# A change to a kernel

A Trainium2 kernel in raw Bass. Each change is traced through the code before it is run; then its result is given, and at the end why.

## The inputs

From the reference program:

~~~python
D_MODEL = 1024
BATCH = 1
SEQ = 256
DEPTH = 2
CHUNK = 64
N_HEADS = 16
HEAD_DIM = 64
IDX_HEADS = 8
IDX_DIM = 64
TOPK_MAX = 256
A_QBLOCK = 64
B_QBLOCK = 128
ROPE_THETA = 10000.0
D_FF = 2816
N_EXPERTS = 8
TOP_K = 2
RMS_EPS = 1e-6
kernel_name = "yoco_dsa_fox_moe_trunk"
_drawn_inputs = setup_inputs
def setup_inputs(seed: int = 0) -> dict:
    key = jax.random.key(seed)
    ks = jax.random.split(key, 20)
    n_a = DEPTH // 2
    n_b = DEPTH - n_a
    n_dense = (DEPTH + 1) // 2
    n_moe = DEPTH // 2
    hd = N_HEADS * HEAD_DIM
    a_in_width = 3 * hd + IDX_HEADS * IDX_DIM + IDX_DIM + IDX_HEADS
    out_scale = (2.0 * DEPTH) ** -0.5
    def w(k, shape, fan_in, extra=1.0):
        return jax.random.normal(k, shape, jnp.float32) * (fan_in ** -0.5) * extra
    def gain(k, shape):
        return 1.0 + 0.02 * jax.random.normal(k, shape, jnp.float32)
    return {
        "x": jax.random.normal(ks[0], (BATCH, SEQ, D_MODEL), jnp.float32),
        "a_norm": gain(ks[1], (n_a, D_MODEL)),
        "a_w_in": w(ks[2], (n_a, D_MODEL, a_in_width), D_MODEL),
        "a_w_out": w(ks[3], (n_a, hd, D_MODEL), hd, out_scale),
        "kv_norm": gain(ks[4], (D_MODEL,)),
        "w_kv": w(ks[5], (D_MODEL, 2 * hd + N_HEADS), D_MODEL),
        "b_f": 3.0 + 0.5 * jax.random.normal(ks[6], (N_HEADS,), jnp.float32),
        "b_norm": gain(ks[7], (n_b, D_MODEL)),
        "b_w_q": w(ks[8], (n_b, D_MODEL, hd), D_MODEL),
        "b_w_out": w(ks[9], (n_b, hd, D_MODEL), hd, out_scale),
        "ffn_norm": gain(ks[10], (DEPTH, D_MODEL)),
        "dense_w_gate_up": w(ks[11], (n_dense, D_MODEL, 2 * D_FF), D_MODEL),
        "dense_w_down": w(ks[12], (n_dense, D_FF, D_MODEL), D_FF, out_scale),
        "moe_router": w(ks[13], (n_moe, D_MODEL, N_EXPERTS), D_MODEL),
        "moe_w_gate_up": w(ks[14], (n_moe, N_EXPERTS, D_MODEL, 2 * D_FF), D_MODEL),
        "moe_w_down": w(ks[15], (n_moe, N_EXPERTS, D_FF, D_MODEL), D_FF, out_scale),
        "final_norm": gain(ks[16], (D_MODEL,)),
    }
def setup_inputs(seed=0):
    import zlib
    import numpy as np
    out = dict(_drawn_inputs(seed))
    spreads = {}
    factors = {'kv_norm': 3.601, 'b_norm': 8.0, 'final_norm': 2.862}
    for name, (base, spread) in spreads.items():
        noise = np.random.default_rng([zlib.crc32(name.encode()), seed]).standard_normal(out[name].shape)
        drawn = base * np.exp(spread * noise) if base else spread * noise
        out[name] = __import__('jax').numpy.asarray(drawn.astype(out[name].dtype))
    for name, factor in factors.items():
        out[name] = (out[name] * factor).astype(out[name].dtype)
    return out
~~~

## The kernel

This version passes the check below. Parts that the changes do not touch are left out, as marked.

~~~python
from contextlib import ExitStack
import numpy as np
import concourse.bass as bass
from concourse import mybir
F32 = mybir.dt.float32
F32R = mybir.dt.float32r
I32 = mybir.dt.int32
ALU = mybir.AluOpType
ACT = mybir.ActivationFunctionType
AX_X = mybir.AxisListType.X
P = 128
SEQ = 256
D = 1024
HEADS = 16
HD = 64
IDX_HEADS = 8
F = 2816
EXPERTS = 8
CHUNK = 64
TOPK = 64
EPS = 1e-6
T = SEQ // P
KC = D // P
FB = F // 256
HALF = 512
UNIT = 4 * HALF
A_TAIL = HD + IDX_HEADS
LOG = P + SEQ
BLOCKS = [
# ... lines 30 to 32 left out
    ("copy_q", 0), ("copy_q", 1),
    ("res", 0), ("res", 1),
    ("router", 0),
# ... lines 36 to 41 stand in the diff
    return before + (FFN_UNITS if b >= 10 else 0)
# ... lines 43 to 53 stand in the diff
    for b, (kind, _) in enumerate(BLOCKS):
        if kind in WIDTH and first_unit(b) == u:
            return KC * WIDTH[kind]
# ... lines 57 to 59 left out
def down_unit(b, blocks=FB):
# ... lines 61 to 68 left out
    def __init__(self, sem, n=0):
        self.sem, self.n = sem, n
    def by(self, instruction, k=1):
# ... lines 72 to 74 left out
def trunk(nc, x, pre_stream, moe_stream, gain_cols, final_norm, b_f, consts, out):
    with ExitStack() as ctx:
        def sb(name, shape, dt=F32):
            return ctx.enter_context(nc.sbuf_tensor(name, shape, dt))
        def sem(name):
            return ctx.enter_context(nc.semaphore(name))
# ... lines 81 to 88 left out
        xhat = sb("xhat", [P, T, D])
        scratch = sb("scratch", [P, 2304])
        cst = sb("cst", [P, 5 * P + LOG + 4 * HD])
        score = sb("score", [P, LOG])
        masks = sb("masks", [P, LOG])
        gains = sb("gains", [P, 5 * KC])
        bf_rows = sb("bf_rows", [P, HEADS])
        small = sb("small", [P, 480])
        flag = sb("flag", [P, 1], I32)
# ... lines 98 to 108 stand in the diff
        prob = scratch[:, 2 * LOG:4 * LOG].rearrange("p (b n) -> p b n", b=2)
        probT = scratch[:, 4 * LOG:6 * LOG].rearrange("p (b n) -> p b n", b=2)
        silu = scratch[:, 0:512].rearrange("p (b n) -> p b n", b=2)
        hid = scratch[:, 512:1024].rearrange("p (b n) -> p b n", b=2)
# ... lines 113 to 116 left out
        ident = cst[:, 0:P]
# ... lines 118 to 122 left out
        cos = cst[:, 5 * P + LOG:5 * P + LOG + 2 * HD].rearrange("p (t n) -> p t n", t=T)
        sin = cst[:, 5 * P + LOG + 2 * HD:5 * P + LOG + 4 * HD].rearrange("p (t n) -> p t n", t=T)
        neg_fT = sb("neg_fT", [P, SEQ])
# ... lines 126 to 130 left out
        ssq, ms, std, rstd = part(10), part(10), part(10), part(10)
        wi = part(16).rearrange("p (t n) -> p t n", t=T)
        top8 = part(16).rearrange("p (t n) -> p t n", t=T)
        row_max, neg_max, row_sum, row_inv, full_max = part(32), part(32), part(32), part(32), part(32)
        fz = part(32).rearrange("p (t n) -> p t n", t=T)
        fa, fe, fl, lf = part(32), part(32), part(32), part(32)
        f_tok = part(32).rearrange("p (t n) -> p t n", t=T)
        r_in = row_max[:, 0:28].rearrange("p (t n) -> p t n", t=T)
# ... lines 139 to 143 left out
        gate = fe[:, 0:16].rearrange("p (t n) -> p t n", t=T)
        slot = fl[:, 0:16].rearrange("p (t n) -> p t n", t=T)
# ... lines 146 to 152 stand in the diff
        spread_turned, spread_hi, spread_lo = sem("spread_turned"), sem("spread_hi"), sem("spread_lo")
        tile0_done, evict_dve, evict_act = sem("tile0_done"), sem("evict_dve"), sem("evict_act")
        rope_cos, rope_done, block_turned, turned_out = sem("rope_cos"), sem("rope_done"), sem("block_turned"), sem("turned_out")
        index_key_copy = sem("index_key_copy")
        index_done, relu_done, score_step = sem("index_done"), sem("relu_done"), sem("score_step")
        mask_made = sem("mask_made")
# ... lines 159 to 165 stand in the diff
        route_step, route_exp, route_cum = sem("route_step"), sem("route_exp"), sem("route_cum")
        pick_made, gathered, token_hi, token_lo = sem("pick_made"), sem("gathered"), sem("token_hi"), sem("token_lo")
        gate_picked, scattered = sem("gate_picked"), sem("scattered")
        shifted = sem("shifted")
        h_final, gain_landed, out_made, stored = sem("h_final"), sem("gain_landed"), sem("out_made"), sem("stored")
# ... lines 171 to 183 left out
        for kind, _ in BLOCKS:
            for t in range(T):
# ... lines 186 to 188 left out
                else:
                    n_dve += 1
                    block_evict.append((evict_dve, n_dve))
# ... lines 192 to 197 stand in the diff
            return T * ROPING.index(b) + t + 1
        def evict_of(b, t):
            return block_evict[T * b + t]
        def bank_of(b, t):
            return (b % 2) * 2 + t
        def block_ready(eng, b, t):
            if t == 0:
                eng.wait_ge(tile0_done, b + 1)
            else:
# ... lines 207 to 209 left out
        def units_of(b):
            n = 1 if BLOCKS[b][0] in WIDTH else 2
            return range(first_unit(b), first_unit(b) + n)
# ... lines 213 to 218 stand in the diff
                s, _ = raw_slot(u)
                src = pre_stream[u, :, 0:words] if u < PRE else moe_stream[u - PRE, :, :]
                sp.dma_start(raw_at(s, words), src).then_inc(landed[s], 16)
# ... lines 222 to 232 stand in the diff
                load(u)
            for m in range(RING):
                if m < RING_PRE:
                    split_done(max(v for v in range(PRE) if v % RING_PRE == m) + 1)
                elif m == RING_PRE:
                    sp.wait_ge(pv_done, 2 * HEADS)
                load(PRE + m)
            def stream(first, last, back):
                with sp.Fori(first, last) as j:
                    for s in range(RING):
                        split_done(j * RING + (PRE - RING + s + 1))
                        sp.dma_start(raw_at(s, UNIT), moe_stream[j * RING + (s - back)]).then_inc(landed[s], 16)
# ... lines 245 to 255 left out
        def _(act):
            def hi(u):
                s, n = raw_slot(u)
                words = words_of(u)
                act.wait_ge(landed[s], 16 * n)
                if u >= SPLIT:
                    act.wait_ge(used, u - (SPLIT - 1))
                nc.scalar.activation(w_hi[:, u % SPLIT, 0:words], raw_at(s, words), ACT.Copy).then_inc(hi_made, 1)
            def norm(n):
                for t in range(T):
                    nc.scalar.activation(xhat[:, t, :], h[:, t, :], ACT.Square,
                                         accum_out=ssq[:, 2 * n + t:2 * n + t + 1]).then_inc(squares, 1)
# ... lines 268 to 280 stand in the diff
            def turn_out(b):
                kind, c = BLOCKS[b]
                for t in range(T):
# ... lines 284 to 310 stand in the diff
                        use(u)
                    if b - 1 in bs and b - 1 in TURNING:
                        turn_out(b - 1)
                    after_block(b)
                    if b == 3:
                        for i in range(IDX_HEADS):
                            act.wait_ge(index_done, i + 1)
                            if i >= 2:
                                act.wait_ge(score_step, 2 * (i - 1))
                            nc.scalar.activation(relu[:, i % 2, :], ps[:, 6 + i % 2, 0:LOG], ACT.Relu).then_inc(relu_done, 1)
# ... lines 321 to 327 stand in the diff
                        if n >= 2:
                            act.wait_ge(probs_turned, g - 1)
                        for t, cols in ((0, slice(0, P)), (1, slice(P, LOG))):
# ... lines 331 to 354 stand in the diff
                if b >= 1:
# ... lines 356 to 358 left out
                    nc.scalar.activation(hid_hi[:, (b - 1) % 2, :, :],
                                         ps[:, 6 + (b - 1) % 2, :].rearrange("p (c n) -> p c n", c=2),
                                         ACT.Copy).then_inc(hid_hi_made, 1)
                if b < FB:
                    use(DENSE_U + gate_up_unit(b, 1))
                    for t in range(T):
                        if t == 0:
                            act.wait_ge(gu_tile0, b + 1)
                        else:
# ... lines 368 to 392 stand in the diff
                nc.scalar.activation(r_exp[:, t, :], r_in[:, t, 0:EXPERTS], ACT.Exp, bias=r_neg[:, t:t + 1]).then_inc(route_exp, 1)
            def hi_moe(it, m):
# ... lines 395 to 398 left out
                nc.scalar.activation(w_hi[:, (PRE + m) % SPLIT, :], raw_at(s, UNIT), ACT.Copy).then_inc(hi_made, 1)
# ... lines 400 to 464 left out
        def _(dve):
            def lo(u):
                words = words_of(u)
                s, _ = raw_slot(u)
                n = dve_part(words)
                dve.wait_ge(hi_made, u + 1)
                nc.vector.tensor_tensor(w_lo[:, u % SPLIT, 0:n], raw_at(s, n), w_hi[:, u % SPLIT, 0:n].bitcast(F32),
                                        ALU.subtract).then_inc(lo_made_dve, 1)
            def norm(n):
                c = 2 * n
                dve.wait_ge(squares, 2 * (n + 1))
                nc.vector.tensor_scalar(ms[:, c:c + 2], ssq[:, c:c + 2], 1.0 / D, EPS, ALU.mult, ALU.add).then_inc(mean_made, 1)
# ... lines 477 to 490 stand in the diff
                        if g is None:
                            ins = nc.vector.tensor_tensor(x_lo[:, c, :], src, hi_part, ALU.subtract)
                        else:
                            ins = nc.vector.scalar_tensor_tensor(x_lo[:, c, :], src, gains[:, g * KC + c:g * KC + c + 1],
                                                                 hi_part, ALU.mult, ALU.subtract)
                        ins.then_inc(spread_lo, 1)
            f_steps = Count(f_step)
            def rope(b):
                kind, _ = BLOCKS[b]
                heads = 1 if kind == "tail_a" else 8
                for t in range(T):
                    block_ready(dve, b, t)
                    if t == 0 and b - 1 in TURNING:
                        dve.wait_ge(block_turned, turn_no(b - 1, T - 1))
# ... lines 505 to 538 stand in the diff
                if b in ROPING:
                    rope(b)
                elif kind == "res":
                    for t in range(T):
                        block_ready(dve, b, t)
                        cols = h[:, t, c * HALF:(c + 1) * HALF]
                        nc.vector.tensor_tensor(cols, ps[:, bank_of(b, t), :], cols, ALU.add).then_inc(evict_dve, 1)
                elif kind == "tail_f":
                    forget()
# ... lines 548 to 554 stand in the diff
                for i in range(IDX_HEADS):
# ... lines 556 to 575 left out
            rounds = [0]
            def blocks(bs):
                for b in bs:
                    for u in units_of(b):
                        lo(u + AHEAD)
                        if b in range(4, 8):
                            choose_keys()
                            rounds[0] += 1
                    after_block(b)
# ... lines 585 to 591 stand in the diff
                        if n >= 2:
                            dve.wait_ge(exp_done, 2 * (g - 1))
                        for t, cols in ((0, slice(0, P)), (1, slice(P, LOG))):
                            src, dst = ps[:, n % 2, cols], logit[:, n % 2, cols]
                            add = (masks if k == 0 else causal)[:, cols]
# ... lines 597 to 600 left out
                        if k == 0:
                            nc.vector.tensor_scalar(neg_max[:, two], row_max[:, two], -1.0, None, ALU.mult).then_inc(masked, 1)
                        else:
# ... lines 604 to 610 stand in the diff
                        dve.wait_ge(exp_done, 2 * (g + 1))
                        nc.vector.reciprocal(row_inv[:, two], row_sum[:, two]).then_inc(inv_made, 1)
                        dve.wait_ge(inv_made, g + 1)
                        dve.wait_ge(pv_done, g + 1)
# ... lines 615 to 637 stand in the diff
                if b >= 1:
# ... lines 639 to 642 left out
                if b < FB:
                    lo(DENSE_U + gate_up_unit(b, 1) + AHEAD)
                    for t in range(T):
# ... lines 646 to 670 stand in the diff
                dve.wait_ge(route_step, route.n)
            nc.vector.memset(r_in[:, :, EXPERTS:14], TAKEN).then_inc(route_step, 1)
# ... lines 673 to 675 left out
            dve.wait_ge(evict_dve, n_dve)
# ... lines 677 to 809 left out
        def _(pool):
# ... lines 811 to 814 left out
            def lo(u):
                pool.wait_ge(hi_made, u + 1)
                lo_part(u % SPLIT, raw_slot(u)[0], words_of(u))
            def rope(b):
                heads = 1 if BLOCKS[b][0] == "tail_a" else 8
                for t in range(T):
                    pool.wait_ge(evict_dve, evict_of(b, t)[1])
                    a, w = stage[:, t, 0:heads * HD], turned[:, t, 0:heads * HD]
                    if heads == 1:
# ... lines 824 to 829 stand in the diff
                if b == B_KV[0]:
# ... lines 831 to 836 left out
            def stream(first, last):
                with pool.Fori(first, last) as j:
                    for m in range(FFN_UNITS):
                        pool.wait_ge(hi_made, j * FFN_UNITS + (PRE + AHEAD + m + 1))
# ... lines 841 to 852 left out
        def _(pe):
            def mm3(dst, xh, xl, wh, wl, first, last):
                pe.matmul(dst, xh, wh, start=first, stop=False)
                pe.matmul(dst, xh, wl, start=False, stop=False)
                return pe.matmul(dst, xl, wh, start=False, stop=last)
            def split_of(u):
# ... lines 859 to 887 stand in the diff
                            cols = slice(k * width, (k + 1) * width)
                            toks = slice(t * P, (t + 1) * P)
                            mm = mm3(ps[:, bank_of(b, t), 0:width], x_hi[:, c, toks], x_lo[:, c, toks],
                                     wh[:, cols], wl[:, cols], c == 0, c == KC - 1)
                        if i == len(us) - 1 and t == 0:
                            mm.then_inc(tile0_done, 1)
                    mm.then_inc(used, 1)
            def turn(b):
                for t in range(T):
                    if b in ROPING:
                        pe.wait_ge(rope_done, rope_no(b, t))
                    else:
                        pe.wait_ge(*evict_of(b, t))
                    before = TURNING.index(b) - 1
                    if before >= 0:
                        pe.wait_ge(turned_out, T * before + t + 1)
                    n = 1 if BLOCKS[b][0] == "tail_a" else 4
# ... lines 905 to 916 stand in the diff
                        index()
                if bs[-1] in TURNING:
# ... lines 919 to 939 stand in the diff
                                               start=False, stop=True)
                        mm.then_inc(logits_done, 1)
                    if 1 <= n <= HEADS:
# ... lines 943 to 946 left out
                            pe.wait_ge(probT_made, g - 1)
# ... lines 948 to 954 stand in the diff
                        if m >= 2:
                            pe.wait_ge(head_out, 2 * (g - 1))
                        cols = slice(m * HD, (m + 1) * HD)
                        bank = 6 + m % 2
                        pe.matmul(ps[:, bank, 0:HD], probT[:, m % 2, 0:P], val[:, 0, cols], start=True, stop=True)
# ... lines 960 to 965 stand in the diff
                pe.matmul(ps[:, 6, 0:HEADS], upper, l0, start=True, stop=True)
                pe.matmul(ps[:, 6, HEADS:2 * HEADS], ones, l0, start=True, stop=False)
                pe.matmul(ps[:, 6, HEADS:2 * HEADS], upper, l1, start=False, stop=True)
# ... lines 969 to 988 stand in the diff
                            toks = slice(t * P, (t + 1) * P)
                            for k in range(4):
                                c = 4 * i + k
                                mm = mm3(ps[:, 4 + t, :], x_hi[:, c, toks], x_lo[:, c, toks],
                                         wh[:, k * HALF:(k + 1) * HALF], wl[:, k * HALF:(k + 1) * HALF], c == 0, c == KC - 1)
                            if i == 1 and t == 0:
                                mm.then_inc(gu_tile0, 1)
                        mm.then_inc(used, 1)
                    if b >= 1 and i == 0:
                        n = b - 1
                        pe.wait_ge(hid_done, T * (n + 1))
# ... lines 1000 to 1005 left out
                        mm.then_inc(hid_turned, 1)
                if b >= 1:
# ... lines 1008 to 1010 left out
                    for t in range(T):
                        toks = slice(t * P, (t + 1) * P)
                        for c in range(2):
                            for k in range(2):
                                cols = slice(k * D + c * HALF, k * D + (c + 1) * HALF)
                                mm = mm3(ps[:, 2 * t + c, :], hid_hi[:, n % 2, k, toks], hid_lo[:, n % 2, k, toks],
# ... lines 1017 to 1040 stand in the diff
                i = (PRE + m) % SPLIT
                return w_hi[:, i, :], w_lo[:, i, :]
            def gather(it, e):
                pe.wait_ge(pick_made, it * 4 + 2 * (e + 1))
                if e >= 1:
                    pe.wait_ge(added, it * 8 + 4 * e)
                for c in range(KC):
                    for t in range(T):
                        mm = pe.matmul(ps[:, 6 + c // 4, (c % 4) * P:(c % 4 + 1) * P], xhat[:, t, c * P:(c + 1) * P],
                                       pick[:, t, :], start=(t == 0), stop=(t == T - 1))
                mm.then_inc(gathered, 1)
# ... lines 1052 to 1140 left out
    chunks = np.where(col // CHUNK <= row // CHUNK, 0.0, NEG)
# ... lines 1142 to 1146 left out
    cos, sin = np.cos(ang), np.sin(ang)
# ... lines 1148 to 1203 left out
~~~

## The check

Each version is built for the chip and then run in the instruction-level simulator with its race detector on. The run must end, and the outputs must be finite and agree with the reference within bounds. A version can fail by a data race, a semaphore race, a deadlock, NaN or inf, wrong values, a read of memory that it has not written, or a refusal by the build. The simulator fills memory that was never written with NaN and refuses most reads of bytes that still belong to an earlier tile.

## Change 1, to the kernel above

~~~diff
--- before.py
+++ after.py
@@ -36,6 +36,7 @@
 ]
 WIDTH = {"tail_a": A_TAIL, "tail_f": HEADS, "router": EXPERTS}
 B_A, B_OUT_A, B_KV, B_Q, B_OUT_B, B_ROUTER = range(0, 8), range(8, 10), range(10, 15), range(15, 17), range(17, 19), 19
+SPREAD_A, SPREAD_B = 1, 5
 FFN_UNITS = 3 * FB
 def first_unit(b):
     before = sum(1 if BLOCKS[i][0] in WIDTH else 2 for i in range(b))
@@ -43,11 +44,12 @@
 DENSE_U = first_unit(9) + 2
 PRE = first_unit(B_ROUTER) + 1
 MOE_UNITS = EXPERTS * FFN_UNITS
-RING_PRE = 7
+RING_PRE = 6
 RING = 11
 SPLIT = 3
 AHEAD = 3
 ROUTE_EXP, ROUTE_CHOSEN, ROUTE_STEPS = 5, 9, 17
+ZEROED = 5
 NEG = -1e30
 TAKEN = -3e38
 def unit_words(u):
@@ -98,11 +100,12 @@
         ps = ctx.enter_context(nc.psum_tensor("ps", [P, 8, HALF], F32))
         region = raw[:, RING_PRE * UNIT:RING * UNIT]
         qT = region[:, 0:2048].rearrange("p (c t) -> p c t", c=KC)
-        kT = region[:, 2048:4096].rearrange("p (c t) -> p c t", c=KC)
-        val = region[:, 4096:6144].rearrange("p (t d) -> p t d", t=T)
-        qiT = region[:, 6144:7168].rearrange("p (c t) -> p c t", c=IDX_HEADS // 2)
-        kiT = region[:, 7168:7424]
-        relu = region[:, 7424:7424 + 2 * LOG].rearrange("p (b n) -> p b n", b=2)
+        kT = region[:, 2048:6144].rearrange("p (o c t) -> p o c t", o=2, c=KC)
+        val = region[:, 6144:8192].rearrange("p (t d) -> p t d", t=T)
+        qiT = region[:, 8192:9216].rearrange("p (c t) -> p c t", c=IDX_HEADS // 2)
+        relu = region[:, 9216:9216 + 2 * LOG].rearrange("p (b n) -> p b n", b=2)
+        kiT_low = region[:, 9984:10240]
+        kiT_high = scratch[:, 2048:2304]
         stage = scratch[:, 0:1024].rearrange("p (t n) -> p t n", t=T)
         turned = scratch[:, 1024:2048].rearrange("p (t n) -> p t n", t=T)
         logit = scratch[:, 0:2 * LOG].rearrange("p (b n) -> p b n", b=2)
@@ -146,7 +149,9 @@
         r_den, r_inv, r_neg = lf[:, 0:2], lf[:, 2:4], lf[:, 4:6]
         r_most = lf[:, 6:7]
         fin_gain = raw[:, 0:D]
-        x_landed, consts_landed, small_landed = sem("x_landed"), sem("consts_landed"), sem("small_landed")
+        x_landed, ident_landed, consts_landed, small_landed = (sem(n) for n in (
+            "x_landed", "ident_landed", "consts_landed", "small_landed"))
+        zeroed = sem("zeroed")
         landed = [sem(f"landed{s}") for s in range(RING)]
         hi_made, lo_made_dve, lo_made_pool, used = sem("hi_made"), sem("lo_made_dve"), sem("lo_made_pool"), sem("used")
         squares, mean_made, std_made, rstd_made, xhat_made = (sem(n) for n in ("squares", "mean_made", "std_made", "rstd_made", "xhat_made"))
@@ -159,7 +164,7 @@
         logits_done, masked, exp_done, probs_turned, probT_made = (sem(n) for n in ("logits_done", "masked", "exp_done", "probs_turned", "probT_made"))
         pv_done, inv_made, head_out = sem("pv_done"), sem("inv_made"), sem("head_out")
         max_step = sem("max_step")
-        f_step, f_exp, f_ln, f_cum, f_out, padded = (sem(n) for n in ("f_step", "f_exp", "f_ln", "f_cum", "f_out", "padded"))
+        f_step, f_exp, f_ln, f_cum, f_out = (sem(n) for n in ("f_step", "f_exp", "f_ln", "f_cum", "f_out"))
         gu_tile0, silu_done, hid_done, hid_turned, hid_hi_made, hid_lo_made = (sem(n) for n in (
             "gu_tile0", "silu_done", "hid_done", "hid_turned", "hid_hi_made", "hid_lo_made"))
         added = sem("added")
@@ -192,6 +197,14 @@
         TURNING = [b for b, (kind, _) in enumerate(BLOCKS) if kind.startswith(("rope", "copy", "tail_a"))]
         ROPING = [b for b, (kind, _) in enumerate(BLOCKS) if kind.startswith(("rope", "tail_a"))]
         TURNED = T * len(TURNING)
+        def norm_of(b):
+            return None if BLOCKS[b][0] == "res" else 0 if b in B_A else 2 if b < B_ROUTER else 3
+        def rstd_of(b, t):
+            return rstd[:, 2 * norm_of(b) + t:2 * norm_of(b) + t + 1]
+        def spread_bank(s, j):
+            return 2 + j % 2 if s in (SPREAD_A, SPREAD_B) else 4 + j
+        def spread_round(n):
+            return (n - 6) // 4 if n >= 6 and n % 4 == 2 else None
         def turn_no(b, t):
             return T * TURNING.index(b) + t + 1
         def rope_no(b, t):
@@ -213,6 +226,7 @@
         block = ctx.enter_context(nc.Block())
         @block.sync
         def _(sp):
+            sp.dma_start(ident, consts[:, 0:P]).then_inc(ident_landed, 16)
             sp.dma_start(h[:, :, :], x[0].rearrange("(t p) d -> p t d", p=P)).then_inc(x_landed, 16)
             def load(u):
                 words = words_of(u)
@@ -222,11 +236,11 @@
             def split_done(n):
                 sp.wait_ge(lo_made_dve, n)
                 sp.wait_ge(lo_made_pool, n)
+            sp.dma_start(gains[:, :], gain_cols).then_inc(small_landed, 16)
+            sp.dma_start(bf_rows[:, :], b_f.partition_broadcast(P)).then_inc(small_landed, 16)
             for u in range(RING_PRE):
-                if u == 1:
-                    sp.dma_start(cst[:, :], consts).then_inc(consts_landed, 16)
-                    sp.dma_start(gains[:, :], gain_cols).then_inc(small_landed, 16)
-                    sp.dma_start(bf_rows[:, :], b_f.partition_broadcast(P)).then_inc(small_landed, 16)
+                if u == 2:
+                    sp.dma_start(cst[:, P:], consts[:, P:]).then_inc(consts_landed, 16)
                 load(u)
             for u in range(RING_PRE, PRE):
                 split_done(u - RING_PRE + 1)
@@ -268,13 +282,13 @@
                 act.wait_ge(mean_made, n + 1)
                 c = 2 * n
                 nc.scalar.activation(std[:, c:c + 2], ms[:, c:c + 2], ACT.Sqrt).then_inc(std_made, 1)
-            def spread(s):
-                for j in range(KC // 2):
+            def spread(s, rounds=range(KC // 2)):
+                for j in rounds:
                     act.wait_ge(spread_turned, 4 * s + j + 1)
                     if s == 0 and j == 0:
                         act.wait_ge(small_landed, 32)
                     for c in (2 * j, 2 * j + 1):
-                        src = ps[:, 4 + j % 2, (c % 2) * SEQ:(c % 2 + 1) * SEQ]
+                        src = ps[:, spread_bank(s, j), (c % 2) * SEQ:(c % 2 + 1) * SEQ]
                         g = SPREAD[s]
                         scale = 1.0 if g is None else gains[:, g * KC + c:g * KC + c + 1]
                         nc.scalar.activation(x_hi[:, c, :], src, ACT.Copy, scale=scale).then_inc(spread_hi, 1)
@@ -284,27 +298,35 @@
                     act.wait_ge(block_turned, turn_no(b, t))
                     src = ps[:, 4 + t, :].rearrange("p (c n) -> p c n", c=4)
                     tok = slice(t * P, (t + 1) * P)
+                    low, high = slice(0, HD), slice(HD, P)
                     if kind == "tail_a":
-                        nc.scalar.activation(kiT[:, tok], ps[:, 4 + t, 0:P], ACT.Copy).then_inc(turned_out, 1)
+                        nc.scalar.activation(kiT_low[low, tok], ps[low, 4 + t, 0:P], ACT.Copy)
+                        nc.scalar.activation(kiT_high[high, tok], ps[high, 4 + t, 0:P], ACT.Copy).then_inc(turned_out, 1)
+                    elif kind.endswith("k"):
+                        nc.scalar.activation(kT[low, 0, 4 * c:4 * c + 4, tok], src[low], ACT.Copy)
+                        nc.scalar.activation(kT[high, 1, 4 * c:4 * c + 4, tok], src[high], ACT.Copy).then_inc(turned_out, 1)
                     else:
-                        dst = {"rope_index": qiT}.get(kind, kT if kind.endswith("k") else qT)
+                        dst = qiT if kind == "rope_index" else qT
                         scale = HD ** -0.5 if kind.endswith("q") else 1.0
                         nc.scalar.activation(dst[:, 4 * c:4 * c + 4, tok], src, ACT.Copy, scale=scale).then_inc(turned_out, 1)
             def use(u):
                 hi(u + AHEAD)
             def after_block(b):
                 kind, c = BLOCKS[b]
+                if kind in ("v", "copy_k", "copy_q"):
+                    act.wait_ge(rstd_made, norm_of(b) + 1)
                 if kind == "v":
                     for t in range(T):
                         block_ready(act, b, t)
-                        nc.scalar.activation(val[:, t, c * HALF:(c + 1) * HALF], ps[:, bank_of(b, t), :],
-                                             ACT.Copy).then_inc(evict_act, 1)
+                        nc.scalar.activation(val[:, t, c * HALF:(c + 1) * HALF], ps[:, bank_of(b, t), :], ACT.Copy,
+                                             scale=rstd_of(b, t)).then_inc(evict_act, 1)
                 if kind in ("copy_k", "copy_q"):
                     for t in range(T):
                         block_ready(act, b, t)
                         if t == 0 and b - 1 in TURNING:
                             act.wait_ge(block_turned, turn_no(b - 1, T - 1))
-                        nc.scalar.activation(stage[:, t, :], ps[:, bank_of(b, t), :], ACT.Copy).then_inc(evict_act, 1)
+                        nc.scalar.activation(stage[:, t, :], ps[:, bank_of(b, t), :], ACT.Copy,
+                                             scale=rstd_of(b, t)).then_inc(evict_act, 1)
             def blocks(bs):
                 for b in bs:
                     for u in units_of(b):
@@ -321,7 +343,7 @@
                 if bs[-1] in TURNING:
                     turn_out(bs[-1])
             def attention(k):
-                for n in range(HEADS + 1):
+                for n in range(HEADS + 3):
                     if n < HEADS:
                         g = k * HEADS + n
                         act.wait_ge(masked, g + 1)
@@ -331,24 +353,27 @@
                             nc.scalar.activation(prob[:, n % 2, cols], logit[:, n % 2, cols], ACT.Exp,
                                                  bias=neg_max[:, 2 * n + t:2 * n + t + 1],
                                                  accum_out=row_sum[:, 2 * n + t:2 * n + t + 1]).then_inc(exp_done, 1)
-                    if n >= 1:
+                    if 1 <= n <= HEADS:
                         g = k * HEADS + n - 1
                         act.wait_ge(probs_turned, g + 1)
                         if n - 1 >= 2:
                             act.wait_ge(pv_done, g - 1)
                         nc.scalar.activation(probT[:, (n - 1) % 2, :], ps[:, 4 + (n - 1) % 2, 0:LOG], ACT.Copy).then_inc(probT_made, 1)
+                    if spread_round(n) is not None:
+                        spread((SPREAD_A, SPREAD_B)[k], [spread_round(n)])
+            spread(0)
+            for u in range(AHEAD - 1):
+                hi(u)
             act.wait_ge(x_landed, 16)
             norm(0)
-            for u in range(AHEAD):
-                hi(u)
-            spread(0)
+            hi(AHEAD - 1)
             blocks(B_A)
             attention(0)
-            spread(1)
             blocks(B_OUT_A)
+            spread(2)
             act.wait_ge(evict_dve, evict_of(B_OUT_A[-1], T - 1)[1])
             norm(1)
-            spread(2)
+            act.wait_ge(rstd_made, 2)
             for b in range(FB + 1):
                 if b < FB:
                     use(DENSE_U + gate_up_unit(b, 0))
@@ -368,25 +393,25 @@
                             act.wait_ge(used, DENSE_U + gate_up_unit(b, 1) + 1)
                         if b >= 1:
                             act.wait_ge(hid_done, T * (b - 1) + t + 1)
-                        nc.scalar.activation(silu[:, t, :], ps[:, 4 + t, 0:256], ACT.Silu).then_inc(silu_done, 1)
+                        nc.scalar.activation(silu[:, t, :], ps[:, 4 + t, 0:256], ACT.Silu,
+                                             scale=rstd[:, 2 + t:3 + t]).then_inc(silu_done, 1)
                 if b >= 1:
                     use(DENSE_U + down_unit(b - 1))
+            spread(3)
             act.wait_ge(added, 4)
             norm(2)
-            spread(3)
             blocks(B_KV)
+            spread(4)
             act.wait_ge(f_step, 2)
             nc.scalar.activation(fe[:, :], fa[:, :], ACT.Exp, scale=-1.0).then_inc(f_exp, 1)
             act.wait_ge(f_exp, 1)
             nc.scalar.activation(fl[:, :], fe[:, :], ACT.Ln, bias=1.0).then_inc(f_ln, 1)
-            spread(4)
             blocks(B_Q)
             attention(1)
-            spread(5)
             blocks(B_OUT_B)
+            spread(6)
             act.wait_ge(evict_dve, evict_of(B_OUT_B[-1], T - 1)[1])
             norm(3)
-            spread(6)
             blocks([B_ROUTER])
             act.wait_ge(route_step, ROUTE_EXP)
             for t in range(T):
@@ -477,14 +502,14 @@
                 dve.wait_ge(std_made, n + 1)
                 nc.vector.reciprocal(rstd[:, c:c + 2], std[:, c:c + 2]).then_inc(rstd_made, 1)
                 dve.wait_ge(rstd_made, n + 1)
-                if n < 4:
+                if n == 3:
                     for t in range(T):
                         nc.vector.tensor_scalar(xhat[:, t, :], h[:, t, :], rstd[:, c + t:c + t + 1], None,
                                                 ALU.mult).then_inc(xhat_made, 1)
-            def spread(s):
-                for j in range(KC // 2):
+            def spread(s, rounds=range(KC // 2)):
+                for j in rounds:
                     for c in (2 * j, 2 * j + 1):
-                        src = ps[:, 4 + j % 2, (c % 2) * SEQ:(c % 2 + 1) * SEQ]
+                        src = ps[:, spread_bank(s, j), (c % 2) * SEQ:(c % 2 + 1) * SEQ]
                         g = SPREAD[s]
                         dve.wait_ge(spread_hi, KC * s + 2 * (j + 1))
                         hi_part = x_hi[:, c, :].bitcast(F32)
@@ -505,34 +530,36 @@
                     src = ps[:, bank_of(b, t), 0:heads * HD].rearrange("p (h j d) -> p h j d", j=2, d=HD // 2)
                     w = turned[:, t, 0:heads * HD].rearrange("p (h j d) -> p h j d", j=2, d=HD // 2)
                     if kind == "tail_a":
-                        nc.vector.tensor_scalar(wi[:, t, :], ps[:, bank_of(b, t), HD:A_TAIL], IDX_HEADS ** -0.5, None,
-                                                ALU.mult).then_inc(rope_cos, 1)
-                    c = cos[:, t, :].rearrange("p (j d) -> p j d", j=2)
+                        nc.vector.tensor_scalar(wi[:, t, :], ps[:, bank_of(b, t), HD:A_TAIL], rstd_of(b, t),
+                                                IDX_HEADS ** -0.5, ALU.mult, ALU.mult).then_inc(rope_cos, 1)
                     s = sin[:, t, :].rearrange("p (j d) -> p j d", j=2)
-                    nc.vector.tensor_tensor(
+                    nc.vector.scalar_tensor_tensor(
                         stage[:, t, 0:heads * HD].rearrange("p (h n) -> p h n", n=HD),
-                        ps[:, bank_of(b, t), 0:heads * HD].rearrange("p (h n) -> p h n", n=HD),
-                        cos[:, t, :].unsqueeze(1).to_broadcast([P, heads, HD]), ALU.mult).then_inc(rope_cos, 1)
+                        ps[:, bank_of(b, t), 0:heads * HD].rearrange("p (h n) -> p h n", n=HD), rstd_of(b, t),
+                        cos[:, t, :].unsqueeze(1).to_broadcast([P, heads, HD]), ALU.mult, ALU.mult).then_inc(rope_cos, 1)
                     for j in range(2):
-                        ins = nc.vector.tensor_tensor(w[:, :, j, :], src[:, :, 1 - j, :],
-                                                      s[:, j:j + 1, :].to_broadcast([P, heads, HD // 2]), ALU.mult)
+                        ins = nc.vector.scalar_tensor_tensor(w[:, :, j, :], src[:, :, 1 - j, :], rstd_of(b, t),
+                                                             s[:, j:j + 1, :].to_broadcast([P, heads, HD // 2]),
+                                                             ALU.mult, ALU.mult)
                         ins.then_inc(rope_cos if j == 0 else evict_dve, 1)
             def forget():
                 b = B_KV[-1]
                 for t in range(T):
                     block_ready(dve, b, t)
-                    nc.vector.tensor_tensor(fz[:, t, :], ps[:, bank_of(b, t), 0:HEADS], bf_rows[:, :], ALU.add).then_inc(evict_dve, 1)
+                    nc.vector.scalar_tensor_tensor(fz[:, t, :], ps[:, bank_of(b, t), 0:HEADS], rstd_of(b, t), bf_rows[:, :],
+                                                   ALU.mult, ALU.add).then_inc(evict_dve, 1)
                 dve.wait_ge(evict_dve, evict_of(b, T - 1)[1])
                 zf = fz.rearrange("p t n -> p (t n)")
                 f_steps.by(nc.vector.scalar_tensor_tensor(fa[:, :], zf, -1.0, zf, ALU.mult, ALU.max))
                 f_steps.by(nc.vector.tensor_scalar(f_tok.rearrange("p t n -> p (t n)"), zf, 0.0, None, ALU.min))
+            def forget_sum():
                 dve.wait_ge(f_ln, 1)
                 dve.wait_ge(f_step, 2)
                 f_steps.by(nc.vector.tensor_tensor(lf[:, :], f_tok.rearrange("p t n -> p (t n)"), fl[:, :], ALU.subtract))
+            def forget_out():
                 dve.wait_ge(f_cum, 1)
                 nc.vector.tensor_copy(f_tok.rearrange("p t n -> p (t n)"), ps[:, 6, 0:2 * HEADS]).then_inc(f_out, 1)
-                nc.vector.memset(neg_fT[:, :], 0.0).then_inc(padded, 1)
-                dve.wait_ge(padded, 1)
+                dve.wait_ge(zeroed, ZEROED)
                 nc.vector.tensor_scalar(neg_fT[0:HEADS, :], ps[0:HEADS, 7, 0:SEQ], -1.0, None, ALU.mult).then_inc(f_out, 1)
             def after_block(b):
                 kind, c = BLOCKS[b]
@@ -548,7 +575,8 @@
                 elif kind == "router":
                     for t in range(T):
                         block_ready(dve, b, t)
-                        nc.vector.tensor_copy(r_in[:, t, 0:EXPERTS], ps[:, bank_of(b, t), 0:EXPERTS]).then_inc(evict_dve, 1)
+                        nc.vector.tensor_scalar(r_in[:, t, 0:EXPERTS], ps[:, bank_of(b, t), 0:EXPERTS], rstd_of(b, t), None,
+                                                ALU.mult).then_inc(evict_dve, 1)
             scores = Count(score_step)
             spans = ((slice(0, P), slice(0, P)), (slice(P, LOG), slice(2 * P, LOG)))
             def add_scores():
@@ -585,7 +613,7 @@
                     if b == 3:
                         add_scores()
             def attention(k):
-                for n in range(HEADS + 2):
+                for n in range(HEADS + 3):
                     if n < HEADS:
                         g = k * HEADS + n
                         dve.wait_ge(logits_done, g + 1)
@@ -604,7 +632,7 @@
                             steps.by(nc.vector.tensor_tensor(full_max[:, two], row_max[:, two], f_tok[:, :, n], ALU.add))
                             dve.wait_ge(max_step, steps.n)
                             nc.vector.tensor_tensor(neg_max[:, two], f_tok[:, :, n], full_max[:, two], ALU.subtract).then_inc(masked, 1)
-                    if n >= 2:
+                    if 2 <= n < HEADS + 2:
                         m = n - 2
                         g = k * HEADS + m
                         two = slice(2 * m, 2 * m + 2)
@@ -615,23 +643,24 @@
                         for t in range(T):
                             nc.vector.tensor_scalar(xhat[:, t, m * HD:(m + 1) * HD], ps[:, 6 + m % 2, t * HD:(t + 1) * HD],
                                                     row_inv[:, 2 * m + t:2 * m + t + 1], None, ALU.mult).then_inc(head_out, 1)
+                    if spread_round(n) is not None:
+                        spread((SPREAD_A, SPREAD_B)[k], [spread_round(n)])
             steps = Count(max_step)
-            dve.wait_ge(x_landed, 16)
-            norm(0)
-            for u in range(AHEAD):
-                lo(u)
             dve.wait_ge(small_landed, 32)
             spread(0)
+            for u in range(AHEAD - 1):
+                lo(u)
+            norm(0)
+            lo(AHEAD - 1)
             dve.wait_ge(consts_landed, 16)
             blocks(B_A)
             assert rounds[0] * 8 == TOPK
             nc.vector.tensor_scalar(masks[:, :], score[:, :], TAKEN / 2, NEG, ALU.is_gt, ALU.mult).then_inc(mask_made, 1)
             dve.wait_ge(mask_made, 1)
             attention(0)
-            spread(1)
             blocks(B_OUT_A)
+            spread(2)
             norm(1)
-            spread(2)
             for b in range(FB + 1):
                 if b < FB:
                     lo(DENSE_U + gate_up_unit(b, 0) + AHEAD)
@@ -646,25 +675,27 @@
                         dve.wait_ge(silu_done, T * b + t + 1)
                         if b >= 1 and t == 0:
                             dve.wait_ge(hid_turned, b)
-                        nc.vector.tensor_tensor(hid[:, t, :], ps[:, 4 + t, 256:512], silu[:, t, :], ALU.mult).then_inc(hid_done, 1)
+                        nc.vector.scalar_tensor_tensor(hid[:, t, :], ps[:, 4 + t, 256:512], rstd[:, 2 + t:3 + t], silu[:, t, :],
+                                                       ALU.mult, ALU.mult).then_inc(hid_done, 1)
                 if b >= 1:
                     lo(DENSE_U + down_unit(b - 1) + AHEAD)
             dve.wait_ge(used, DENSE_U + FFN_UNITS)
-            for t in range(T):
-                for c in range(2):
+            for c in range(2):
+                for t in range(T):
                     cols = h[:, t, c * HALF:(c + 1) * HALF]
                     nc.vector.tensor_tensor(cols, ps[:, 2 * t + c, :], cols, ALU.add).then_inc(added, 1)
+            spread(3)
             norm(2)
-            spread(3)
             blocks(B_KV)
             spread(4)
+            forget_sum()
             blocks(B_Q)
+            forget_out()
             dve.wait_ge(f_out, 2)
             attention(1)
-            spread(5)
             blocks(B_OUT_B)
+            spread(6)
             norm(3)
-            spread(6)
             route = Count(route_step)
             def link(ins):
                 route.by(ins)
@@ -824,6 +855,12 @@
                         nc.gpsimd.tensor_tensor(stage[:, t, HD:2 * HD], a, w, ALU.add).then_inc(index_key_copy, 1)
                         pool.wait_ge(index_key_copy, t + 1)
                     nc.gpsimd.tensor_tensor(a, a, w, ALU.add).then_inc(rope_done, 1)
+            zeros = (kT[HD:P, 0, :, :], kT[0:HD, 1, :, :], kiT_low[HD:P, :], kiT_high[0:HD, :], neg_fT[:, :])
+            for i, block_of_zeros in enumerate(zeros):
+                if i:
+                    pool.wait_ge(zeroed, i)
+                nc.gpsimd.memset(block_of_zeros, 0.0).then_inc(zeroed, 1)
+            assert len(zeros) == ZEROED
             for u in range(AHEAD):
                 lo(u)
             for b in range(len(BLOCKS)):
@@ -859,29 +896,35 @@
                 pe.wait_ge(lo_made_dve, u + 1)
                 pe.wait_ge(lo_made_pool, u + 1)
                 return w_hi[:, u % SPLIT, :], w_lo[:, u % SPLIT, :]
-            def spread(s):
-                if s in (1, 5):
-                    pe.wait_ge(head_out, 2 * HEADS * (1 if s == 1 else 2))
-                else:
-                    pe.wait_ge(xhat_made, T * {0: 1, 2: 2, 3: 3, 4: 3, 6: 4}[s])
+            def spread(s, rounds=range(KC // 2)):
+                src = xhat if s in (SPREAD_A, SPREAD_B) else h
                 if s == 4:
                     pe.wait_ge(turned_out, turn_no(B_KV[1], T - 1))
-                for j in range(KC // 2):
-                    if j >= 2:
-                        pe.wait_ge(spread_lo, KC * s + 2 * (j - 1))
+                for j in rounds:
+                    if s == 0 and j == 0:
+                        pe.wait_ge(x_landed, 16)
+                    elif s in (SPREAD_A, SPREAD_B):
+                        pe.wait_ge(head_out, 2 * (HEADS * (s == SPREAD_B) + 4 * (j + 1)))
+                        if j >= 2:
+                            pe.wait_ge(spread_lo, KC * s + 2 * (j - 1))
+                    elif s in (2, 6):
+                        pe.wait_ge(*evict_of((B_OUT_A if s == 2 else B_OUT_B)[j // 2], T - 1))
+                    elif s == 3:
+                        pe.wait_ge(added, T * (j // 2 + 1))
                     for c in (2 * j, 2 * j + 1):
                         for t in range(T):
                             at_col = (c % 2) * SEQ + t * P
-                            mm = pe.transpose(ps[:, 4 + j % 2, at_col:at_col + P], xhat[:, t, c * P:(c + 1) * P], ident)
+                            mm = pe.transpose(ps[:, spread_bank(s, j), at_col:at_col + P], src[:, t, c * P:(c + 1) * P], ident)
                     mm.then_inc(spread_turned, 1)
-                pe.wait_ge(spread_lo, KC * (s + 1))
-            def project(b):
+            def project(b, s=None):
                 kind, _ = BLOCKS[b]
                 width = WIDTH.get(kind, HALF)
                 us = units_of(b)
                 chunks = KC // len(us)
                 for i, u in enumerate(us):
                     wh, wl = split_of(u)
+                    if s is not None:
+                        pe.wait_ge(spread_lo, KC * s + (i + 1) * chunks)
                     for t in range(T):
                         for k in range(chunks):
                             c = i * chunks + k
@@ -905,12 +948,12 @@
                     for i in range(n):
                         mm = pe.transpose(ps[:, 4 + t, i * P:(i + 1) * P], stage[:, t, i * P:(i + 1) * P], ident)
                     mm.then_inc(block_turned, 1)
-            def blocks(bs):
+            def blocks(bs, s):
                 for b in bs:
-                    if b - 2 in bs:
+                    if b - 2 in bs or b in B_Q:
                         for t in range(T):
                             pe.wait_ge(*evict_of(b - 2, t))
-                    project(b)
+                    project(b, s if b == bs[0] else None)
                     if b - 1 in bs and b - 1 in TURNING:
                         turn(b - 1)
                     if b == 3:
@@ -919,21 +962,22 @@
                     turn(bs[-1])
             def index():
                 pe.wait_ge(turned_out, turn_no(1, T - 1))
+                pe.wait_ge(zeroed, ZEROED)
                 for i in range(IDX_HEADS):
                     if i >= 2:
                         pe.wait_ge(relu_done, i - 1)
-                    rows, c, bank = slice((i % 2) * HD, (i % 2 + 1) * HD), i // 2, 6 + i % 2
-                    pe.matmul(ps[:, bank, 0:P], qiT[rows, c, 0:P], kiT[rows, 0:P], start=True, stop=True)
-                    pe.matmul(ps[:, bank, P:LOG], qiT[rows, c, P:SEQ], kiT[rows, :], start=True, stop=True).then_inc(index_done, 1)
+                    c, bank, key = i // 2, 6 + i % 2, (kiT_low, kiT_high)[i % 2]
+                    pe.matmul(ps[:, bank, 0:P], qiT[:, c, 0:P], key[:, 0:P], start=True, stop=True)
+                    pe.matmul(ps[:, bank, P:LOG], qiT[:, c, P:SEQ], key, start=True, stop=True).then_inc(index_done, 1)
             def attention(k):
-                for n in range(HEADS + 2):
+                for n in range(HEADS + 3):
                     if n < HEADS:
                         g = k * HEADS + n
                         if n >= 2:
                             pe.wait_ge(masked, g - 1)
-                        rows, c = slice((n % 2) * HD, (n % 2 + 1) * HD), n // 2
+                        c = n // 2
                         for t, cols, keys in ((0, slice(0, P), P), (1, slice(P, LOG), SEQ)):
-                            mm = pe.matmul(ps[:, n % 2, cols], qT[rows, c, t * P:(t + 1) * P], kT[rows, c, 0:keys],
+                            mm = pe.matmul(ps[:, n % 2, cols], qT[:, c, t * P:(t + 1) * P], kT[:, n % 2, c, 0:keys],
                                            start=True, stop=(k == 0))
                             if k == 1:
                                 mm = pe.matmul(ps[:, n % 2, cols], ident[:, n:n + 1].to_broadcast([P, P]), neg_fT[:, 0:keys],
@@ -948,7 +992,7 @@
                         for i in range(3):
                             mm = pe.transpose(ps[:, 4 + m % 2, i * P:(i + 1) * P], prob[:, m % 2, i * P:(i + 1) * P], ident)
                         mm.then_inc(probs_turned, 1)
-                    if n >= 2:
+                    if 2 <= n < HEADS + 2:
                         m = n - 2
                         g = k * HEADS + m
                         pe.wait_ge(probT_made, g + 1)
@@ -960,6 +1004,8 @@
                         pe.matmul(ps[:, bank, HD:2 * HD], probT[:, m % 2, P:2 * P], val[:, 0, cols], start=True, stop=False)
                         pe.matmul(ps[:, bank, HD:2 * HD], probT[:, m % 2, 2 * P:LOG], val[:, 1, cols],
                                   start=False, stop=True).then_inc(pv_done, 1)
+                    if spread_round(n) is not None:
+                        spread((SPREAD_A, SPREAD_B)[k], [spread_round(n)])
             def forget():
                 pe.wait_ge(f_step, 3)
                 l0, l1 = lf[:, 0:HEADS], lf[:, HEADS:2 * HEADS]
@@ -969,20 +1015,21 @@
                 pe.matmul(ps[0:HEADS, 7, 0:P], l0, upper, start=True, stop=True)
                 pe.matmul(ps[0:HEADS, 7, P:SEQ], l0, ones, start=True, stop=False)
                 pe.matmul(ps[0:HEADS, 7, P:SEQ], l1, upper, start=False, stop=True).then_inc(f_cum, 1)
-            pe.wait_ge(consts_landed, 16)
+            pe.wait_ge(ident_landed, 16)
             spread(0)
-            blocks(B_A)
+            blocks(B_A, 0)
             pe.wait_ge(mask_made, 1)
             pe.wait_ge(*evict_of(7, T - 1))
             pe.wait_ge(turned_out, turn_no(5, T - 1))
             attention(0)
-            spread(1)
-            blocks(B_OUT_A)
+            blocks(B_OUT_A, SPREAD_A)
             spread(2)
             for b in range(FB + 1):
                 for i in range(2):
                     if b < FB:
                         wh, wl = split_of(DENSE_U + gate_up_unit(b, i))
+                        if b == 0:
+                            pe.wait_ge(spread_lo, KC * 2 + 4 * (i + 1))
                         for t in range(T):
                             if b >= 1 and i == 0:
                                 pe.wait_ge(hid_done, T * (b - 1) + t + 1)
@@ -1017,24 +1064,25 @@
                                          wh[:, cols], wl[:, cols], n == 0 and k == 0, n == FB - 1 and k == 1)
                     mm.then_inc(used, 1)
             spread(3)
-            blocks(B_KV)
+            blocks(B_KV, 3)
+            spread(4)
+            blocks(B_Q, 4)
+            pe.wait_ge(consts_landed, 16)
             forget()
-            spread(4)
-            blocks(B_Q)
             pe.wait_ge(turned_out, turn_no(B_Q[-1], T - 1))
             pe.wait_ge(*evict_of(B_KV[3], T - 1))
             pe.wait_ge(f_out, 2)
             attention(1)
-            spread(5)
-            blocks(B_OUT_B)
+            blocks(B_OUT_B, SPREAD_B)
             spread(6)
-            blocks([B_ROUTER])
+            blocks([B_ROUTER], 6)
             pe.wait_ge(route_step, ROUTE_CHOSEN)
             pe.matmul(ps[:, 6, 0:8], upper, chosen[:, 0, :], start=True, stop=True)
             pe.matmul(ps[:, 6, 8:16], ones, chosen[:, 0, :], start=True, stop=False)
             pe.matmul(ps[:, 6, 8:16], upper, chosen[:, 1, :], start=False, stop=True)
             pe.matmul(ps[:, 6, 16:24], ones, chosen[:, 0, :], start=True, stop=False)
             pe.matmul(ps[:, 6, 16:24], ones, chosen[:, 1, :], start=False, stop=True).then_inc(route_cum, 1)
+            pe.wait_ge(xhat_made, T)
             def split_of_moe(it, m):
                 pe.wait_ge(lo_made_dve, it * (2 * FFN_UNITS) + (PRE + m + 1))
                 pe.wait_ge(lo_made_pool, it * (2 * FFN_UNITS) + (PRE + m + 1))
~~~

### Trace

1. The hunks in order.
 - Constants: `SPREAD_A, SPREAD_B = 1, 5`, `RING_PRE` 7→6, `ZEROED = 5`.
 - `region` layout: `kT` doubled to two zero-padded halves, `kiT` split into `kiT_low` in `region` and `kiT_high` in `scratch[:, 2048:2304]`.
 - Semaphores: `ident_landed` and `zeroed` added, `padded` removed.
 - Helpers `norm_of`, `rstd_of`, `spread_bank`, `spread_round`.
 - SP: `ident` is loaded first, the other constants at u == 2.
 - ACT: `spread` by rounds and banks, `turn_out` in halves, `rstd` as scale, order of norm and spread swapped.
 - DVE: `xhat` is made only for n == 3, `rstd` is folded into rope, forget, router and hid, and the dense adds run with c outermost.
 - Pool: five memsets.
 - PE: `spread` reads `h`, its final `spread_lo` wait is removed, `project` takes `s` and waits per unit, attention does spread rounds, index and logits use full 128-row operands, and `forget` moves after B_Q.

2. Space of `region`: slots 6 to 10 give 5*2048 = 10240 words. `kT` 2048:6144 is 2*8*256. `val` ends at 8192, `qiT` at 9216, `relu` at 9984, `kiT_low` at 10240. It fits exactly. The body of `raw_slot` is left out; the printed load loops are written in terms of `RING_PRE`.

3. Does `kiT_high` collide in `scratch`? `probT` is 1536:2304, so it overlaps. ACT writes `probT` only in attention, after its eight `act.wait_ge(index_done, i + 1)`, so PE has finished reading `kiT_high`. `turned` ends at 2048. No collision.

4. Zeros: Pool writes the unused halves and `neg_fT` and raises `zeroed` to 5. PE waits `zeroed, ZEROED` in `index()` before any key read, and DVE waits it before it writes `neg_fT`. ACT writes the other partition halves, which are disjoint. MoE loads into slot 6 wait `pv_done, 2 * HEADS`, so the zero halves of `kT` survive both attentions.

5. Constants: PE's first transpose waits `ident_landed`. `upper` and `ones` are first read in `forget()`, after `pe.wait_ge(consts_landed, 16)`. `cos` and `sin` follow DVE's wait on the same semaphore. These reads are covered.

6. Start-up order: DVE does spread(0), lo(0), lo(1), norm(0), lo(2). ACT does spread(0), hi(0), hi(1), norm(0), hi(2). The square output into `xhat` is not read by spread(0), which reads `h` after `x_landed`. No cycle appears.

7. Spread 0, 2, 3, 4 and 6 use banks 4 to 7, one per round, so no round reuses a bank. Does gate_up at b == 0, writing `ps[:, 4 + t, :]`, overtake spread(2)? Unit i = 0 waits `spread_lo` 16+4 = 20, meaning rounds 0 and 1, which are banks 4 and 5, have been read. Rounds 2 and 3 sit in 6 and 7. The wait matches the banks.
 For spread(3), the adds now run c outer, so `added` 2 means columns 0:512 for both t, which is what rounds 0 and 1 read. That also matches.

8. B_KV to B_Q: project(15) writes banks 2, 3 after the eviction of 13, and project(16) writes 0, 1 after that of 14, by `or b in B_Q`. `forget()` writes banks 6 and 7 after project(15) waited `spread_lo` 40. `f_step` 3 comes from `forget_sum`, placed before `blocks(B_Q)` on DVE, so there is no cycle.

9. Attention rounds: `spread_round(n)` gives 0, 1, 2, 3 at n = 6, 10, 14, 18, and the loop now runs to 18. Round j needs `head_out` for heads 0 to 4j+3; at n = 6 DVE has done m = 3 at n = 5. Banks are 2, 3, 2, 3, unused by attention (0, 1, 4 to 7). Reuse by round 2 waits `spread_lo` 8s+2, by round 3 8s+4. The rounds are ordered among themselves.

10. What follows round 3? The removed `pe.wait_ge(spread_lo, KC * (s + 1))` held PE until every round had been read. The replacement is `pe.wait_ge(spread_lo, KC * s + (i + 1) * chunks)` in `project`, with chunks = 4 for a two-unit block. After attention(0), block 8 goes to `bank_of` = (8 % 2)*2 + t = 0, 1. Unit i = 0 waits 12 and touches no spread bank; unit i = 1 waits 16 before block 9 writes 2, 3. That side is ordered.

11. After attention(1), `blocks(B_OUT_B, SPREAD_B)` starts with block 17. `bank_of(17, t)` = (17 % 2)*2 + t = 2, 3, exactly the spread banks. Unit i = 0 waits `spread_lo` 40+4 = 44. Round 3 itself already waited KC*5 + 2*(3-1) = 44, so this wait adds nothing. PE then issues `mm3` with `start` True into bank 2 for t = 0 and bank 3 for t = 1.
 Bank 2: round 2's readers on DVE stand at n = 14, ahead of the DVE instructions raising `head_out` to 64, which round 3 waited for, so bank 2 is free.
 Bank 3: round 3's transposes have just been issued; ACT reads them after `spread_turned` 24, and DVE reads them after `spread_hi` 48.

12. Does another wait order those reads before the t = 1 matmuls? `split_of(u)` waits for hi/lo of the first unit of block 17, made three units ahead, during B_Q, before attention(1). `b - 2 in bs or b in B_Q` is false for 17. `spread_lo` 48 is awaited only at i = 1, after the bank 3 writes. No line orders them. The Trainium skill's PSUM page states that TensorE writing a bank × quadrant while ScalarE or VectorE reads it is a collision the chip does not arbitrate, to be guarded with semaphores by bank.

13. Remaining places: block 19 writes 2, 3 after spread(6), which waited for the eviction of 18; spread(6) uses 4 to 7, and block 17 was evicted too. The gather reads `xhat` after `xhat_made, T`. These hold.

14. Weighing: the first attention's spread is safe because block 8 uses banks 0 and 1, but block 17 is odd and lands on banks 2 and 3. The missing order between PE's first writes to bank 3 and the ACT and DVE reads of spread round 3 exists on every schedule, though the t = 0 matmuls may give the readers time, so values might even come out right. A race detector working from semaphores should report it. The forecast is a data race on PSUM bank 3.

Verdict before the run: it fails with a data race (chance of passing: 6 in 100).

### Result

The version failed with a data race.

~~~text
PsumBankConflict: PSUM bank conflict (core 0): Activation READ(ps) and the earlier PE WRITE(ps) both use PSUM bank 3, partitions 0-31, and nothing orders them: the earlier instruction is PE instruction #2150 and engine Activation is only synchronized with PE instructions through #2132.
Prior Instruction I-9345 :  PE Matmult out=[dt.float32@ps_set+1536:[[4096, 128], [1, 512]]] in=[dt.float32r@w_hi_set+4608:[[6144, 128], [1, 512]], dt.float32r@x_lo_set+384:[[2048, 128], [1, 128]]] start_tensor_calc=False stop_tensor_calc=False tile_size=(128, 128) tile_position=(0, 0) 
Current Instruction I-1277 : ACT Activation wait:S[spread_turned]>=24 out=[dt.float32r@x_hi_set+1536:[[2048, 128], [1, 256]]] in=[dt.float32@ps_set+1536:[[4096, 128], [1, 256]], 0, 1, 0] func=ActivationFunctionType.Copy  update:S[spread_hi]++1
~~~

## Trying a fix

Steps 11 and 12 found this fault: PE #2150 is block 17's t = 1 matmul into bank 3, and the Activation waiting `spread_turned` 24 reads round 3 there. A repair must make PE wait for `spread_lo` 48 before block 17's first unit.

~~~diff
--- before.py
+++ after.py
@@ -925,5 +925,5 @@
                     wh, wl = split_of(u)
                     if s is not None:
-                        pe.wait_ge(spread_lo, KC * s + (i + 1) * chunks)
+                        pe.wait_ge(spread_lo, KC * (s + 1) if s == SPREAD_B else KC * s + (i + 1) * chunks)
                     for t in range(T):
                         for k in range(chunks):
~~~

`spread_lo` 48 follows all of DVE's round 3 reads, and those wait for `spread_hi` 48, so ACT's reads are covered too, and round 2's in bank 2. Neither engine needs block 17 to reach 48, so no cycle appears. Block 8 uses banks 0 and 1, and the other spreads keep waits that match their banks. The remaining risk is a later fault hidden by this one, in the router or the expert loop. Chance of passing: 88 in 100.

The patched version passed the check.

The run confirms that waiting for all of round 3 removes the reported conflict and that no other fault shows in the simulator; the patched version was not run on a chip. The patch cures the race with more order than needed. "must make PE wait for `spread_lo` 48 before block 17's first unit" is too strong: the t = 0 matmuls write bank 2, already free, so their overlap with round 3's readers is given up.

## Why change 1 failed

The deciding rule comes from the message and from the PSUM page of the Trainium skill: accesses to one bank × quadrant by two engines need a semaphore. Before the change, the closing `pe.wait_ge(spread_lo, KC * (s + 1))`, with banks 4 and 5 for spread, protected these lines. A chip can be harmed too: the page describes a collision error and wrong reads, and a matmul with `start` True that lands before a read overwrites the transposes.

The trace in hindsight. The forecast was right. Steps 11 and 12 decided it, and both hold. The result names the ACT read; the DVE reads of the same round are exposed as well by the code, though the message does not name them. It is consistent with step 11's finding that bank 2 is free, but that finding rests on the code: the message names one conflict. Step 14's doubt that values "might even come out right" was not put to the output comparison, since the run stopped at the conflict, but the message has PE's write into bank 3 earlier than the ACT read, so in this run the t = 0 matmuls did not give that reader time. Step 2 leaves `raw_slot` open because its body is left out; the patched version keeps that layout and passed. No second fault showed.

To carry over. When a change interleaves transposes into an earlier loop, moves them to other PSUM banks and replaces the closing wait by per-unit waits, compute for each following block which banks its first unit writes and which reader count that unit really awaits. Do so for every instance, since here block 8 was safe and block 17 was not.
